# A change to a kernel

A Trainium2 kernel in Tile. Each change is traced through the code before it is run; then its result is given, and at the end why.

## The inputs

From the reference program:

~~~python
D_MODEL = 1024
BATCH = 1
SEQ = 1024
DEPTH = 1
PLE_DIM = 256
HEAD_DIM = 64
RWKV_HEADS = 8
RWKV_DIM = RWKV_HEADS * HEAD_DIM
DECAY_LORA = 64
ICLR_LORA = 64
GATE_LORA = 128
GN_EPS = 64e-5
ATTN_GROUPS = ((128, 1), (512, 4), (2048, 16))
HEADS_PER_GROUP = 4
ATTN_HEADS = HEADS_PER_GROUP * len(ATTN_GROUPS)
ATTN_DIM = ATTN_HEADS * HEAD_DIM
ATTN_OUT_DIM = HEADS_PER_GROUP * HEAD_DIM
BAND_BLOCK = 128
ROPE_THETA = 10000.0
NEG_INF = -1e30
D_FF = 2816
RMS_EPS = 1e-6
N_BRANCHES = 2
RWKV_COLS = 3 * RWKV_DIM + DECAY_LORA + ICLR_LORA + GATE_LORA
ATTN_COLS = 3 * ATTN_DIM
GATE_COLS = N_BRANCHES * D_MODEL
IN_COLS = RWKV_COLS + ATTN_COLS + GATE_COLS
kernel_name = 'hybrid_rwkv7_dilated_attn_macaron_block'
_first_inputs = setup_inputs
_narrow_inputs = setup_inputs
~~~

The reference program's inputs, by name, type and shape:

~~~text
x: float32 [1, 1024, 1024]
p: float32 [1, 1, 1024, 256]
positions: int32 [1, 1024]
ffn1_norm: float32 [1, 1024]
ffn1_w_gate: float32 [1, 1024, 2816]
ffn1_w_up: float32 [1, 1024, 2816]
ffn1_w_down: float32 [1, 2816, 1024]
mix_norm: float32 [1, 1024]
w_in: float32 [1, 1024, 6144]
rwkv_mu: float32 [1, 1792]
rwkv_w0: float32 [1, 512]
rwkv_w2: float32 [1, 64, 512]
rwkv_a0: float32 [1, 512]
rwkv_a2: float32 [1, 64, 512]
rwkv_g2: float32 [1, 128, 512]
rwkv_k_k: float32 [1, 512]
rwkv_k_a: float32 [1, 512]
rwkv_r_k: float32 [1, 8, 64]
rwkv_gn_w: float32 [1, 512]
rwkv_gn_b: float32 [1, 512]
q_norm: float32 [1, 64]
k_norm: float32 [1, 64]
w_br_rwkv: float32 [1, 512, 1024]
w_br_attn: float32 [1, 256, 1024]
w_out: float32 [1, 1024, 1024]
ffn2_norm: float32 [1, 1024]
ffn2_w_gate: float32 [1, 1024, 2816]
ffn2_w_up: float32 [1, 1024, 2816]
ffn2_w_down: float32 [1, 2816, 1024]
ple_norm: float32 [1, 1024]
ple_w_gate: float32 [1, 1024, 1024]
ple_w_proj: float32 [1, 256, 1024]
~~~

## The kernel

This version passes the check below. Parts that the changes do not touch are left out, as marked.

~~~python
from contextlib import ExitStack
import numpy as np
import concourse.bass as bass
import concourse.tile as tile
from concourse import mybir
from concourse._compat import with_exitstack
F32 = mybir.dt.float32
F32R = mybir.dt.float32r
I32 = mybir.dt.int32
AF = mybir.ActivationFunctionType
ALU = mybir.AluOpType
AX = mybir.AxisListType
PSUM = bass.MemoryType.PSUM
DRAM = bass.MemoryType.DRAM
P = 128
T = 1024
NT = 8
D = 1024
KB = 8
FF = 2816
NFB = FF // P
HALF = 512
RW = 512
# ... lines 24 to 26 left out
ATTN0 = 1792
GATE0 = 4096
# ... lines 29 to 31 left out
NFIRST = 11
# ... lines 33 to 40 left out
def _consts():
# ... lines 42 to 49 left out
    for blk in range(2):
        n1[((np.arange(P) % 64) // 16) == 2 * blk + 1, blk] = 1.0
# ... lines 52 to 76 left out
def take(g, n):
    for _ in range(n):
        try:
            yield next(g)
        except StopIteration:
            return
def chain(gs):
    for g in gs:
        yield from g
def later(cond, make):
    yield cond
    yield from make()
def weave(streams, until, burst=0.9):
# ... lines 90 to 96 left out
    while streams and not until():
# ... lines 98 to 103 left out
        if inside is not None:
# ... lines 105 to 118 left out
        except StopIteration:
            streams.remove(pick)
            inside = None if pick is inside else inside
# ... lines 122 to 125 left out
        if r[0]:
            hist.append((now, now + r[0], 1.0 if pick[0] == "F" else r[3] if len(r) > 3 else 0.3))
            del hist[:-64]
        now += r[0]
        wake[id(pick)] = now + r[1]
        if pick[0] == "F":
            inside = pick if len(r) > 2 and r[2] else None
            small = 0.0
        else:
            small += r[0]
# ... lines 136 to 142 stand in the diff
        self.gp = ctx.enter_context(self.pool("gp", space=PSUM))
    def pool(self, name, **kw):
        return self.tc.tile_pool(name=name, bufs=1, reuse_waits="tile", **kw)
    def gbank(self, n=HALF):
        return self.t(self.gp, [P, n], "g", bufs=2)
    def nm(self, s):
        self.n += 1
        return f"{s}_{self.n}"
    def t(self, pool, shape, tag, dt=F32, bufs=None):
        kw = {} if bufs is None else {"bufs": bufs}
        return pool.tile(shape, dt, tag=tag, name=self.nm(tag), **kw)
# ... lines 154 to 160 left out
    def setup_params(self, sp, pp):
        nc, a = self.nc, self.a
        rows = self.t(sp, [PC_ROWS, P], "prow")
        for nme, c0, n in (("ffn1_norm", PC_N1, 8), ("rwkv_mu", PC_MU, 14), ("rwkv_w0", PC_W0, 4), ("rwkv_a0", PC_A0, 4),
# ... lines 165 to 167 left out
            nc.sync.dma_start(rows[c0:c0 + n], a[nme].rearrange("(b p) -> b p", p=P))
# ... lines 169 to 172 left out
    def col(self, c0, j=0):
        return self.pc[:, c0 + j:c0 + j + 1]
# ... lines 175 to 189 left out
        nc.vector.tensor_scalar(out=yi, in0=yi, scalar1=-1, scalar2=0x5F3759DF, op0=ALU.mult, op1=ALU.add)
        for _ in range(3):
            nc.vector.tensor_tensor(out=u, in0=y, in1=y, op=ALU.mult)
            nc.vector.scalar_tensor_tensor(out=u, in0=u, scalar=-0.5, in1=v, op0=ALU.mult, op1=ALU.mult)
            nc.vector.scalar_tensor_tensor(out=y, in0=u, scalar=1.5, in1=y, op0=ALU.add, op1=ALU.mult)
        return y
    def split(self, dst, src, lo_eng=None, hi_scale=None):
        nc = self.nc
# ... lines 198 to 209 stand in the diff
        mm(ps, lhsT=l[0], rhs=r[0], start=first, stop=False)
        mm(ps, lhsT=l[0], rhs=r[1], start=False, stop=False)
        mm(ps, lhsT=l[1], rhs=r[0], start=False, stop=last)
    def norm_sq(self, x, i, sp, junk=None):
        if i % 4 == 0:
            self.ss = self.t(sp, [P, 64], "nss", bufs=2)[:, :4]
        sq = self.t(sp, [P, D], "nsq") if junk is None else junk()
        self.nc.scalar.activation(sq, x[i], AF.Square, accum_out=self.ss[:, i % 4:i % 4 + 1])
# ... lines 218 to 224 left out
    def hs(self, hT, kb, lo, n):
        t = hT[kb]
# ... lines 227 to 239 left out
    def xnorm(self, x, hf, ss, sp, out):
        nc = self.nc
        nc.vector.tensor_scalar(out=ss, in0=ss, scalar1=1.0 / D, scalar2=1e-6, op0=ALU.mult, op1=ALU.add)
        rs = self.rsqrt(sp, ss, "nrs")
        xn = []
        for i in range(4):
# ... lines 246 to 250 left out
            xn.append(xt)
        return xn
    def ntrans(self, xn, kb, pp, ps=None):
        if ps is None:
# ... lines 255 to 258 left out
    def forms_0(self, F, xn, gcol, nq, pp):
        V, A = self.nc.vector, self.nc.scalar
        F["B21"] = [self.f32_slot(F, f"f6{2 + q2}", [P, 2, HALF]) for q2 in range(2)]
        for q in range(4):
# ... lines 263 to 274 left out
            self.split(self.form(F, 4, q), t)
            yield
    def forms_1(self, F, xn, gcol, fw, sp, pp):
        V, A, G = self.nc.vector, self.nc.scalar, self.nc.gpsimd
        b12, b11, b22, b21 = [], [], [], F["B21"]
        for q2 in range(2):
            b11.append(self.t(sp, [P, 2, HALF], "act", bufs=3))
            for q in range(2):
                f = F[2][2 * q2 + q]
                G.tensor_tensor(out=b11[q2][:, q], in0=f[:, 0].bitcast(F32), in1=f[:, 1].bitcast(F32), op=ALU.add)
# ... lines 285 to 291 stand in the diff
            A.activation(b12[-1][:, q % 2], ps, AF.Copy, scale=g1)
            A.activation(b22[-1][:, q % 2], ps2, AF.Copy, scale=g2)
        yield
        flip = False
        def put(n, op, l, r):
            nonlocal flip
            for q2 in range(2):
                if op is None:
                    t = l[q2]
# ... lines 301 to 303 left out
                for q in range(2):
                    flip = not flip
                    self.split(self.form(F, n, 2 * q2 + q), t[:, q], lo_eng=V if flip else G)
        put(3, ALU.subtract, b12, b22)
# ... lines 308 to 314 left out
        put(6, ALU.add, b11, b12)
# ... lines 316 to 326 left out
    def st_slot(self):
        return self.t(self.wp, [P, 2, 1024], "wsp", dt=F32R, bufs=3).rearrange("p s (c f) -> p s c f", c=2)
    def st_mm(self, ps, op, f, first, last):
        X, c = op
# ... lines 331 to 342 left out
    def st_pre_ops(self, Rs, nq):
        G = self.nc.gpsimd
        out = []
        for R, tag in zip(Rs, ("nta", "ntb")):
# ... lines 347 to 349 left out
            self.split(X[:, :, 0], R[:, 3], lo_eng=G)
            self.split(X[:, :, 1], t, lo_eng=G)
            out.append({4: (X, 0), 2: (X, 1)})
        return out
    def ffn_up(self, wg, wu, F, R0, ops0, wr, nq, fw, sp, pp, actD, wd, forms):
        nc = self.nc
        V, A, G = nc.vector, nc.scalar, nc.gpsimd
        t0, t1 = slice(0, HALF), slice(HALF, T)
        class S:
            pass
        def state(w, acts):
            s = S()
            s.gate, s.act, s.done, s.first = w == 0, acts, {}, acts is None
            return s
        def use(s, f, ts, v, eng):
            a = s.act[f][:, ts]
            if s.gate:
# ... lines 367 to 379 left out
        def mul_new(n2):
            items = []
            for s, n, op in n2:
                s.done[n] = self.gbank() if n == 2 else bank(n)
                items.append((s.done[n], op[n], F[n]))
            self.st_mm_new(items)
        def temp(s, tag):
            if not s.gate:
                return self.t(sp, [P, HALF], tag)
            return self.t(nq, *{"m3": ([P, HALF], "nta"), "m1": ([P, HALF], "ntb"), "m14": ([P, D], "nsq")}[tag])[:, :HALF]
# ... lines 390 to 423 left out
        def new_acts():
            return [self.t(sp, [P, T], "act", bufs=3) for _ in range(2)]
# ... lines 426 to 440 left out
        def both(n):
            X = self.st_slot()
            if n == 3:
                for c in range(2):
                    self.split(X[:, :, c], R0[c][:, 0], lo_eng=G)
            else:
# ... lines 447 to 449 left out
                self.split(X, t, lo_eng=G)
# ... lines 451 to 469 left out
        def raw(i):
# ... lines 471 to 473 left out
        def x3(r):
            X = self.st_slot()
            self.split(X, r[:, 0:4:3], lo_eng=G)
            return {3: (X, 0), 4: (X, 1)}
        def x4(r):
# ... lines 479 to 481 left out
            self.split(X[:, :, 0], t, lo_eng=G)
            return {1: (X, 0)}
        def x1(r):
# ... lines 485 to 487 left out
            self.split(X, t, lo_eng=G)
            return {5: (X, 0), 2: (X, 1)}
        def x2(r):
# ... lines 491 to 493 left out
            self.split(X, t, lo_eng=G)
            return {6: (X, 0), 7: (X, 1)}
        raw(0)
        raw(1)
# ... lines 498 to 503 left out
        for i, (p, w) in enumerate(ms):
            nop = {}
            nr = R.get(2 * p + w + 1)
            def nxt(f):
                if nr is not None:
                    nop.update(f(nr))
                elif f in (x3, x1):
                    step = 0 if f is x3 else 1
# ... lines 512 to 517 left out
            nxt(x3)
            M1(s, op)
            nxt(x4)
# ... lines 521 to 523 left out
            nxt(x1)
            M7(s, op)
            M6(s, op)
            nxt(x2)
            raw(i + 2)
# ... lines 529 to 539 left out
    def down_aform(self, hp, n=None):
        self.nform = self.nform + 1 if n is None else n
        return self.t(hp, [P, 2, HALF], f"h{self.nform % 8}0", dt=F32R)
    def down_forms_53(self, hp, s, a, b, fives):
        V = self.nc.vector
        W = self.st_slot()
        V.tensor_tensor(out=s, in0=a[0], in1=a[1], op=ALU.add)
        X5, X3 = self.down_aform(hp, fives), self.down_aform(hp)
        self.split(X5, s)
        self.split(X3, a[0])
        V.tensor_tensor(out=b[0], in0=b[0], in1=b[1], op=ALU.subtract)
        self.split(W, b[2], lo_eng=self.nc.gpsimd)
# ... lines 552 to 556 left out
    def ffn_down(self, x, load_x, actD, wd, wr, hp, sp, pp, gcol, first, hT, hook, preload):
# ... lines 558 to 575 left out
        def load_b(g, b):
            p0 = per[g] * b
            n = min(per[g], NP - p0)
            R = self.t(wr, [P, 4, HALF], "wr", bufs=2)
            two = R.rearrange("p (q c) n -> p q (c n)", c=2)
            o = 2 * p0
            if g == 0:
                nc.sync.dma_start(R[:, :2 * n], wdb[o:o + 2 * n, :, HALF:].rearrange("c p n -> p c n"))
            elif g == 3:
                nc.sync.dma_start(R[:, :n], wdb[o:o + 2 * n - 1:2, :, 0:HALF].rearrange("c p n -> p c n"))
            else:
# ... lines 587 to 593 stand in the diff
                if g == 3:
                    bb[p] = (R[:, q],)
                else:
                    bb[p] = (R[:, 2 * q], R[:, 2 * q + 1], R[:, 2 * q:2 * q + 2])
                    if g == 1:
                        bb[p] += (W[:, q],)
        def load(g, b):
            if g == 0 and b % 2 == 0:
                load_a(0, 0, b // 2)
                load_a(0, 1, b // 2)
            if g == 1:
                load_a(1, 1, b)
            if g == 3:
                load_a(1, 0, b)
            load_b(g, b)
# ... lines 609 to 612 left out
        def forms(g, p):
# ... lines 614 to 618 left out
            W = self.st_slot()
            if g == 1:
# ... lines 621 to 623 left out
                self.split(X1, s)
                self.split(X4, a22)
                add(V, b[0], b[0], b[3], ALU.subtract)
                add(V, b[1], b[1], b[3])
                self.split(W, b[2], lo_eng=G)
# ... lines 629 to 638 left out
                add(V, b[0], b[0], b[1])
                s, t = a21, b[0]
            self.split(W[:, :, 0], s)
            self.split(W[:, :, 1], t, lo_eng=G)
            return {groups[g][0]: (W[:, :, 0], W[:, :, 1])}
        dest = {1: ((0, 0, 1), (1, 1, 1)), 2: ((1, 0, 1), (1, 1, -1)), 3: ((0, 1, 1), (1, 1, 1)), 4: ((0, 0, 1), (1, 0, 1)),
                5: ((0, 1, 1), (0, 0, -1)), 6: ((1, 1, -1),), 7: ((0, 0, 1),)}
        def drain(n, i, ps):
# ... lines 647 to 653 stand in the diff
            nonlocal nb
            if s >= len(steps):
                return
            g, p = steps[s]
            fs[s] = forms(g, p)
            if p % per[g] == 0:
                nb += 1
                if nb < len(batches):
                    load(*batches[nb])
# ... lines 663 to 665 left out
        load(0, 1)
        ps = {}
        for s, (g, p) in enumerate(steps):
            advance(s + LOOK)
            if (g, p) == (0, 2):
                load_x(range(NT))
            f = fs.pop(s)
            for n in groups[g]:
                l, r = f[n]
                for i in range(4):
# ... lines 676 to 679 left out
                    if p == NP - 1:
                        drain(n, i, ps.pop((n, i)))
                        if n in (7, 6):
                            self.norm_sq(x, i + (4 if n == 6 else 0), sp, junk)
            hook(g, p)
            if g == 3:
                if p == 0:
                    xt = [self.t(hp, [P, D], f"h{6 + q}1") for q in range(2)] + [self.t(sp, [P, D], f"x{q}n") for q in "ab"]
                    xn = self.xnorm(x, 0, self.ss, sp, lambda i: xt[i])
                elif 2 <= p < 10:
                    hT[p - 2][0] = self.half(hp, p - 2, 0)
                    self.norm_kb(xn, p - 2, gcol, hT[p - 2][0], self.gbank())
            if g == 4:
                preload(p)
        xt = [self.t(sp, [P, 2, D], t, bufs=3) for t in ("a1", "a2")]
        return self.xnorm(x, 1, self.ss, sp, lambda i: xt[i // 2][:, i % 2])
    def rwkv(self, hT, sp, pp, filler):
# ... lines 697 to 700 left out
        w_in = a["w_in"]
# ... lines 702 to 714 left out
        for hb in range(4):
            nc.vector.tensor_scalar(out=rki[:, hb], in0=c["ind2"], scalar1=self.col(PC_RK, hb), scalar2=None,
# ... lines 717 to 723 left out
        def zblock(blk, W, hf, dst):
            ps = self.gbank()
            for kb in range(KB):
                self.mm3(ps, (W[:, 0, kb], W[:, 1, kb]), self.hs(hT, kb, hf * HALF, HALF), kb == 0, kb == KB - 1)
                if kb < KB - 1:
                    yield 0.65, 0, True
            u = self.t(sp, [P, HALF + 1], "zu")
            mu = self.col(PC_MU, blk)
            if hf == 0:
                nc.gpsimd.memset(u[:, 0:1], 0.0)
            else:
                nc.scalar.activation(u[:, 0:1], carry[:, blk:blk + 1], AF.Copy)
            nc.scalar.activation(u[:, 1:], ps, AF.Copy, scale=mu)
            nc.vector.scalar_tensor_tensor(out=dst, in0=ps, scalar=omu[:, blk:blk + 1], in1=u[:, 0:HALF],
                                           op0=ALU.mult, op1=ALU.add)
# ... lines 739 to 744 stand in the diff
        sgd = self.t(sp, [P, T], "BK")
        g2 = self.t(sp, [P, RW], "Qn")
        nc.scalar.dma_start(g2, a["rwkv_g2"])
        gD = self.t(self.dp, [T, RW], "gD")
        Wl, Wg = zw(12), zw(13)
        for hf in range(2):
            d = lora[:, hf * HALF:(hf + 1) * HALF]
            run_all(zblock(12, Wl, hf, d))
# ... lines 753 to 757 left out
            for i in range(4 * hf, 4 * hf + 4):
# ... lines 759 to 762 left out
                nc.sync.dma_start(gD[i * P:(i + 1) * P], gs)
        yT = self.t(self.dp, [4, P, T], "yT")
        zt, st, gns = {}, {}, {}
        def zstage(u):
            hb, hf = u // 2, u % 2
            if hf == 0:
                fs = slice(hb * P, (hb + 1) * P)
                gn = self.t(sp, [P, 2, P], "gn", bufs=2)
                nc.scalar.dma_start(gn[:, 0], a["rwkv_gn_w"][fs].partition_broadcast(P))
# ... lines 772 to 778 stand in the diff
                   yT=yT, zt=zt, st=st, Sbd=Sbd, gns=gns)
        done = env["done"] = set()
        units = [(hb, hf) for hb in range(4) for hf in range(2)]
        def sa():
            for u, (hb, hf) in enumerate(units):
                yield lambda: ("z", u) in done and (u < 2 or ("b", u - 2) in done)
                yield from self.wkv_a(env, hb, hf, u)
                done.add(("a", u))
        def sb():
            for u, (hb, hf) in enumerate(units):
                yield lambda: ("a", u) in done and (u < 1 or ("c0", u - 1) in done)
                yield 0, 10
                yield from self.wkv_b(env, hb, hf, u)
                done.add(("b", u))
        def sc():
            for u, (hb, hf) in enumerate(units):
# ... lines 795 to 801 stand in the diff
                done.add(("z", u))
        weave([["B", sb()], ["C", sc()], ["A", sa()], ["F", sz()]] + filler, lambda: ("c", len(units) - 1) in done, BURST)
        return yT
    def wkv_a(self, env, hb, hf, u):
        nc = self.nc
        V, A, G, PE = nc.vector, nc.scalar, nc.gpsimd, nc.tensor
        ident = self.ident
        sp, pp, c = env["sp"], env["pp"], env["c"]
        lora, wl, hw0, ka2, rki, smask = (env[n] for n in ("lora", "wl", "hw0", "ka2", "rki", "smask"))
        fs = slice(hb * P, (hb + 1) * P)
        hsl = slice(hf * HALF, (hf + 1) * HALF)
        r, k, v = (env["zt"][x, hb, hf] for x in range(3))
# ... lines 814 to 818 left out
        sg = self.t(sp, [P, 8, 65], "sg")
        G.memset(sg[:, :, 0:1], 0.0)
        A.activation(sg[:, :, 1:65], c8(ps), AF.Tanh, scale=0.5, bias=hw0[:, hb:hb + 1])
        ta = self.t(sp, [P, HALF], "ta")
        A.activation(ta, ps2, AF.Tanh, scale=0.5, bias=hw0[:, 4 + hb:5 + hb])
# ... lines 824 to 828 left out
        kkc = self.col(PC_KK, hb)
# ... lines 830 to 842 left out
        A.activation(f, ta, AF.Identity, scale=ka2[:, 0, hb:hb + 1], bias=ka2[:, 1, hb:hb + 1])
# ... lines 844 to 873 left out
        for ii in range(2):
            psd = [self.t(pp, [P, 2, 2, P], "t1", bufs=4) for _ in range(2)]
            for i2 in range(2):
                i = 2 * ii + i2
                for e in range(2):
                    qsl = slice(1, 3) if e == 0 else slice(0, 4, 3)
                    for h in range(2):
                        hr = slice(64 * h, 64 * h + 64)
# ... lines 882 to 892 left out
        ur = (slice(64, 128), slice(0, 64))
        qc = slice(0, 64)
# ... lines 895 to 898 left out
        at = self.t(sp, [64, 16, 16], "at")
        aDf = aD.rearrange("e m s t -> (e m) s t")
        for b in range(4):
            bs = slice(16 * b, 16 * b + 16)
            nc.sync.dma_start(at[bs], aDf[:, bs, bs])
        X = self.t(sp, [64, 2, 16, 16], "X")
# ... lines 905 to 929 left out
        for i in range(4):
            PE.matmul(psb[:, 2 * i:2 * i + 2], lhsT=rk[:, i * P:(i + 1) * P], rhs=rki[:, hb], start=True, stop=True)
# ... lines 932 to 953 left out
        TT = self.t(sp, [P, 2, 8, 64], "TT")
# ... lines 955 to 960 left out
        env["st"][hb, hf] = (QR, BKn, UV, SC, TT, PC, bon)
    def wkv_b(self, env, hb, hf, u):
# ... lines 963 to 965 left out
        sp, pp = env["sp"], env["pp"]
        N1, n1m, gD, yT = (env[n] for n in ("N1", "n1m", "gD", "yT"))
        gn = env["gns"][hb]
        QR, BKn, UV, SC, TT, PC, bon = env["st"][hb, hf]
        fs = slice(hb * P, (hb + 1) * P)
        hsl = slice(hf * HALF, (hf + 1) * HALF)
        ur = (slice(64, 128), slice(0, 64))
        vr = (slice(0, 64), slice(64, 128))
        qc, rc = slice(0, 64), slice(64, 128)
# ... lines 975 to 1028 left out
        for m in range(8):
            for e in range(2):
                r0 = slice(ur[e].start, ur[e].start + 32)
# ... lines 1032 to 1034 left out
        for r0 in (slice(0, 32), slice(64, 96)):
# ... lines 1036 to 1065 left out
        for i in range(4):
            for e in range(2):
# ... lines 1068 to 1077 left out
                for h in range(2):
                    hr = slice(64 * h, 64 * h + 64)
# ... lines 1080 to 1082 left out
        for i in range(4):
            for h in range(2):
                hr = slice(64 * h, 64 * h + 64)
# ... lines 1086 to 1088 left out
        for i in range(4):
            for h in range(2):
                hr = slice(64 * h, 64 * h + 64)
# ... lines 1092 to 1094 left out
        env["st"][hb, hf] = (psy, UV, bon)
    def wkv_c(self, env, hb, hf, u):
# ... lines 1097 to 1099 left out
        sp, pp = env["sp"], env["pp"]
        gD, yT = env["gD"], env["yT"]
        gn = env["gns"][hb]
        psy, UV, bon = env["st"][hb, hf]
        fs = slice(hb * P, (hb + 1) * P)
        hsl = slice(hf * HALF, (hf + 1) * HALF)
        vr = (slice(0, 64), slice(64, 128))
        gs = self.t(sp, [P, HALF], "gsl", bufs=1)
        nc.sync.dma_start(gs.rearrange("p (i f) -> p i f", i=4), gD[hsl, fs].rearrange("(i p) f -> p i f", p=P))
        hs_ = lambda t: t.rearrange("p (i h s) -> p i h s", i=4, h=2)
        i4 = lambda t: t.rearrange("p (i f) -> p i f", i=4)
        st = self.t(self.cp, [P, 4, 2], "gst")
# ... lines 1112 to 1119 left out
        env["done"].add(("c0", u))
# ... lines 1121 to 1126 left out
        V.tensor_scalar(out=var, in0=var, scalar1=1.0 / 64, scalar2=64e-5, op0=ALU.mult, op1=ALU.add)
        yield 0, 1.0
        rs_ = self.rsqrt(sp, var, "grs")
        yield 0, 2.0
        V.tensor_tensor(out=hs_(yc), in0=hs_(yc), in1=bc(rs_), op=ALU.mult)
        G.tensor_tensor(out=i4(yc), in0=i4(yc), in1=gn[:, 0:1].to_broadcast([P, 4, P]), op=ALU.mult)
        G.tensor_tensor(out=i4(yc), in0=i4(yc), in1=gn[:, 1:2].to_broadcast([P, 4, P]), op=ALU.add)
        for e in range(2):
            G.tensor_tensor(out=hs_(sq)[vr[e]], in0=UV[vr[e], :, e].rearrange("p i (h s) -> p i h s", h=2),
                            in1=bc(bon)[vr[e]], op=ALU.mult)
        G.tensor_tensor(out=yc, in0=yc, in1=sq, op=ALU.add)
        yield 0, 8.0
        V.tensor_tensor(out=yc, in0=yc, in1=gs, op=ALU.mult)
        pst = self.t(pp, [P, HALF], "t1", bufs=4)
        for i in range(4):
            PE.transpose(pst[:, i * P:(i + 1) * P], yc[:, i * P:(i + 1) * P], ident)
        yo = self.t(sp, [P, HALF], "ysq")
        A.activation(yo, pst, AF.Copy)
        nc.sync.dma_start(yT[hb, :, hsl], yo)
        yield 0.43, 0
    def gate_w(self, b, *to):
        c0 = GATE0 + b * P
        return self.wchunk(self.a["w_in"][:, c0:c0 + P].rearrange("(k p) n -> p k n", p=P), KB, *to)
    def gate(self, hT, W, b, hf, gD, st, more):
        ps = self.gbank()
        for kb in range(KB):
            self.mm3(ps, (W[:, 0, kb], W[:, 1, kb]), self.hs(hT, kb, hf * HALF, HALF), kb == 0, kb == KB - 1)
            if kb < KB - 1:
                yield 0.65, 0, True
        self.nc.scalar.activation(st, ps, AF.Tanh, scale=0.5)
        self.nc.sync.dma_start(gD[b, :, hf * HALF:(hf + 1) * HALF], st)
        yield 0.65, 0, more
    def gates(self, hT, sp, gD, blocks):
        for b in blocks:
            W = self.gate_w(b)
# ... lines 1162 to 1167 stand in the diff
        pi = self.t(self.hp, [P, NT], "pi", dt=I32)
        A.dma_start(pi, a["positions"].rearrange("(i p) -> p i", p=P))
        pf = self.t(self.hp, [P, NT], "pf")
        V.tensor_copy(pf, pi)
        tmp = ta.rearrange("p (q i f) -> p q i f", q=4, i=NT)
        yield
        ang, kf, sn, cs = (tmp[:, q] for q in range(4))
        V.tensor_tensor(out=ang, in0=pf[:, :, None].to_broadcast([P, NT, 32]),
                        in1=self.invf[:, None].to_broadcast([P, NT, 32]), op=ALU.mult)
# ... lines 1177 to 1198 left out
        self.ropeD = self.t(self.dp, [2, 2, P, NT, 64], "ropeD")
        for qk, (nme, sc) in enumerate((("q_norm", 0.125), ("k_norm", 1.0))):
# ... lines 1201 to 1205 left out
            bc = lambda t: t[:, None].to_broadcast([P, NT, 32])
            ct, st = (tb[:, w * HALF:(w + 1) * HALF].rearrange("p (i f) -> p i f", i=NT) for w in range(2))
# ... lines 1208 to 1214 left out
    def qkv_weights(self, g, x):
        c0 = ATTN0 + 768 * x + 256 * g
        return [self.wchunk(self.a["w_in"][b * 512:(b + 1) * 512, c0:c0 + 256].rearrange("(k p) n -> p k n", p=P), 4)
                for b in range(2)]
    def qkv_tile(self, hT, W, tok, dst, more):
        ps = self.gbank(256)
        for kb in range(KB):
            w = W[kb // 4]
            t = hT[kb][tok.start // HALF]
            tk = slice(tok.start % HALF, tok.start % HALF + tok.stop - tok.start, tok.step)
            self.mm3(ps, (t[:, 0, tk], t[:, 1, tk]), (w[:, 0, kb % 4], w[:, 1, kb % 4]), kb == 0, kb == KB - 1)
            if kb % 2 and kb < KB - 1:
# ... lines 1227 to 1240 stand in the diff
            for x in range(2):
                yield lambda: g == 1 and x == 0 or ("post", g - 1 + x, 1 - x, 1) in done
                W = self.qkv_weights(g, x)
                for hf in range(2):
                    raw = self.t(sp, [P, 4, 4, 64], "raw", bufs=2)
                    for i in range(4):
                        o = hf * HALF + i * P
                        yield from self.qkv_tile(hT, W, slice(o, o + P), raw[:, i].rearrange("p h d -> p (h d)"),
                                                 hf == 0 or i < 3)
                    env["raw"][g, x, hf] = raw
            W = self.qkv_weights(g, 2)
            if g == 1:
                vt = env["v"][g] = self.t(sp1, [P, NT, 256], "vt", bufs=2)
            for j in range(NT):
                if g == 1:
                    o = 512 * (j % 2) + j // 2
                    yield from self.qkv_tile(hT, W, slice(o, o + 509, 4), vt[:, j], False)
                    done.add(("v", g, j))
                else:
                    st = self.t(env["mx"], [P, HALF], "gst2", bufs=2)[:, 0:256]
                    yield from self.qkv_tile(hT, W, slice(j * P, (j + 1) * P), st, False)
                    self.nc.sync.dma_start(vD[j * P:(j + 1) * P], st)
            if g == 2:
                yield lambda: ("core", 0) in done
                vt = env["v"][g] = self.t(sp1, [P, NT, 256], "vt", bufs=2)
                self.nc.sync.dma_start(vt, vD.rearrange("(p j) f -> p j f", j=NT))
                for j in range(NT):
                    done.add(("v", g, j))
        done.add("gemm")
    def qk_post(self, sp, sp1, pp, rawD, env):
# ... lines 1271 to 1273 left out
        for g in range(NG):
            yield lambda: g < 2 or ("core", g - 2) in done
            tr = [self.t(sp, [P, 2, T], f"qkT{qk}", bufs=2) for qk in range(2)]
            for n in range(4):
                qk, hf = (n % 2, n // 2) if g == 0 else (n // 2, n % 2)
                Ct, St = self.rt[qk]
                if g == 0:
                    raw = self.t(sp1, [P, T], f"ot{n % 2}").rearrange("p (i h d) -> p i h d", i=4, h=4)
                    nc.sync.dma_start(raw.rearrange("p i h d -> p i (h d)"), rawD[qk, :, hf * 4:hf * 4 + 4])
                else:
                    yield lambda: (g, qk, hf) in env["raw"]
                    raw = env["raw"][g, qk, hf]
                yield 0, 0.6
                isl = slice(hf * 4, hf * 4 + 4)
# ... lines 1288 to 1290 left out
                A.activation(sq, raw, AF.Square)
                t1 = self.t(sp, [P, 4, 4, 64], "rt1", bufs=2)
                G.tensor_tensor(out=t1, in0=raw, in1=bc(Ct, 0, 64), op=ALU.mult)
# ... lines 1294 to 1299 left out
                V.tensor_tensor(out=t2[:, :, :, 0:32], in0=raw[:, :, :, 32:64], in1=bc(St, 0, 32), op=ALU.mult)
                V.tensor_tensor(out=t2[:, :, :, 32:64], in0=raw[:, :, :, 0:32], in1=bc(St, 32, 32), op=ALU.mult)
# ... lines 1302 to 1323 left out
    def unperm(self, dst, src, g, b):
        A = self.nc.scalar
        if g == 0:
            A.activation(dst[:, b * HALF:(b + 1) * HALF], src, AF.Copy)
        elif g == 1:
            d = dst.rearrange("p (h l r) -> p r h l", h=2, r=4)
            s4 = src.rearrange("p (r h l) -> p r h l", r=2, h=2)
            for r in range(2):
                A.activation(d[:, 2 * b + r], s4[:, r], AF.Copy)
        else:
            d = dst.rearrange("p (m j) -> p j m", j=8)
            A.activation(d[:, 4 * b:4 * b + 4], src.rearrange("p (j m) -> p j m", j=4), AF.Copy)
    def attn_core(self, sp, sp1, pp, cm, oD, stD, env):
# ... lines 1337 to 1347 left out
        for g in range(NG):
# ... lines 1349 to 1351 left out
            st = self.t(sp, [P, NT, 2, 4], "ast", bufs=2)
            nks, k0s, Ss = {}, {}, {}
            def scores(j):
# ... lines 1355 to 1361 left out
                for pr in range(2):
                    for h in range(2):
                        hr = slice(64 * h, 64 * h + 64)
# ... lines 1365 to 1379 left out
            for j in range(NT):
# ... lines 1381 to 1391 left out
                if j + 1 < NT:
# ... lines 1393 to 1396 left out
                if j == NT - 1:
# ... lines 1398 to 1409 left out
                if j == 3:
                    ot = [self.t(sp1, [P, T], f"ot{pr}") for pr in range(2)]
# ... lines 1412 to 1418 left out
    def attn_combine(self, sp, oD, stD, fD, dst, out):
# ... lines 1420 to 1447 left out
        for hf in range(2):
            hsl = slice(hf * HALF, (hf + 1) * HALF)
            for pr in range(2):
# ... lines 1451 to 1459 left out
                V.tensor_tensor(out=o[:, 0], in0=o[:, 0], in1=o[:, 2], op=ALU.add)
                self.split(dst[pr][:, :, hsl], o[:, 0])
                yield 0, 4
            out["ya", hf] = True
    def branch_r(self, h2, yT, gateD, mx, out, ready):
        nc, a = self.nc, self.a
        yield ready
        wc = lambda q: self.wchunk(a["w_br_rwkv"][:, q * 256:(q + 1) * 256].rearrange("(k p) n -> p k n", p=P), 4)
# ... lines 1468 to 1481 stand in the diff
        for b in range(KB):
            if b == 2:
                W.append(wc(3))
            nxt = tanh(b + 1) if b < KB - 1 else None
            w = W[b // 2][:, :, :, (b % 2) * P:(b % 2) * P + P]
            for hf in range(2):
                hsl = slice(hf * HALF, (hf + 1) * HALF)
                ps = self.gbank()
                for kb in range(4):
# ... lines 1491 to 1496 left out
            th = nxt
        out["br"] = True
    def merge_a(self, ya, h2, gateD, wr, out, op):
# ... lines 1500 to 1502 left out
        mT = out["mT"] = [[None, None] for _ in range(KB)]
# ... lines 1504 to 1506 left out
        def finish():
            b, hf, s = last
            mT[b][hf] = self.half(h2, b, hf)
            self.split(mT[b][hf], s)
            if b == KB - 1:
                out["mT", hf] = True
        for hf in range(2):
            hsl = slice(hf * HALF, (hf + 1) * HALF)
            yield lambda: ("ya", hf) in out and "br" in out
            for b in range(KB):
# ... lines 1517 to 1526 left out
                s = th if b == KB - 1 else rp
# ... lines 1528 to 1531 left out
                if hf == 0 and b % 2:
                    out["W"].append(self.wcol(a["w_out"], 0, b // 2, op, "wo", 4))
# ... lines 1534 to 1536 left out
    def out_early(self, mT, pp, out):
        yield lambda: ("mT", 0) in out
        W = out["W"]
        for i in range(3):
            ps = self.t(pp, [P, HALF], "dn", bufs=3)
            for kb in range(KB):
                w = W[kb // 2][:, :, kb % 2]
                self.mm3(ps, self.hs(mT, kb, i * P, P), (w[:, 0], w[:, 1]), kb == 0, kb == KB - 1)
# ... lines 1545 to 1550 left out
    def out_proj(self, mT, x, W, early, sp, pp, ready):
        nc = self.nc
        w_out = self.a["w_out"]
        W = [W, []]
        for n in range(2):
            ns = slice(n * HALF, (n + 1) * HALF)
            for i in range(NT):
                if n == 0 and i in early:
                    ps = early[i]
                else:
                    ps = self.t(pp, [P, HALF], "dn", bufs=3)
                    for kb in range(KB):
                        w = W[n][kb // 2][:, :, kb % 2]
                        self.mm3(ps, self.hs(mT, kb, i * P, P), (w[:, 0], w[:, 1]), kb == 0, kb == KB - 1)
                nc.vector.scalar_tensor_tensor(out=x[i][:, ns], in0=ps, scalar=0.5, in1=x[i][:, ns], op0=ALU.mult,
                                               op1=ALU.add)
                if n == 0 and 1 <= i < 4:
                    W[1].append(self.wcol(w_out, 1, i - 1))
                elif n == 0 and i == NT - 1:
                    W[1].append(self.wcol(w_out, 1, 3, sp, "wo", 4))
                if n == 1:
                    ready(i)
    def ple_proj(self, sp, pp, ppD):
        nc, a = self.nc, self.a
        pn, pT = [], []
        def load(hf):
            t = self.t(sp, [P, 4, 256], "pn", bufs=2)
            nc.sync.dma_start(t, a["p"][hf * HALF:(hf + 1) * HALF].rearrange("(i p) f -> p i f", p=P))
            pn.append(t)
        load(0)
# ... lines 1581 to 1583 left out
        load(1)
        yield
        for hf in range(2):
            pT = self.t(sp, [P, 2, 2, HALF], "pT", dt=F32R, bufs=2)
            for kb in range(2):
# ... lines 1589 to 1591 left out
                self.split(pT[:, kb], ps)
            yield
            for i in range(4):
                ts_ = slice(i * P, (i + 1) * P)
                st = self.t(sp, [P, D], "pst", bufs=2)
# ... lines 1597 to 1606 left out
    def ple(self, hT, x, ppD, out, W, xn, hp, wr, sp, pp):
        nc = self.nc
        V, A = nc.vector, nc.scalar
        W = {0: W}
        for n in range(2):
            ns = slice(n * HALF, (n + 1) * HALF)
            for i in range(NT):
                ts_ = slice(i * P, (i + 1) * P)
# ... lines 1615 to 1617 left out
                for kb in range(KB):
                    if n == 0 and i == 3:
                        hT[kb][1] = self.half(hp, kb, 1)
                        self.norm_kb(xn, kb, PC_NP, hT[kb][1], self.gbank())
                    w = W[n][kb // 2][:, :, kb % 2]
                    self.mm3(ps, self.hs(hT, kb, i * P, P), (w[:, 0], w[:, 1]), kb == 0, kb == KB - 1)
                sg = self.t(sp, [P, HALF], "ws", bufs=2)
                A.activation(sg, ps, AF.Sigmoid)
                V.tensor_tensor(out=sg, in0=sg, in1=pw, op=ALU.mult)
                V.tensor_tensor(out=sg, in0=sg, in1=x[i][:, ns], op=ALU.add)
                nc.sync.dma_start(out[ts_, ns], sg)
                if n == 0 and i == 2:
                    W[1] = [self.wcol(self.a["ple_w_gate"], 1, q, *((wr, "wr", 2) if q == 3 else ())) for q in range(4)]
# ... lines 1631 to 1642 stand in the diff
            D_["y"] = self.rwkv(hT, sp, pp, filler)
        with self.pool("as1") as sp1, self.pool("as2", side="right") as sp, self.pool("app", space=PSUM) as pp:
            cm = self.consts(sp, "cst_a")
            self.rt = []
            for qk in range(2):
                tt = [self.t(sp, [P, NT, 64], f"rope{qk}{w}") for w in range(2)]
                for w in range(2):
                    nc.scalar.dma_start(tt[w], self.ropeD[qk, w])
                self.rt.append(tt)
            env = dict(done=done, raw={}, qk={}, v={}, mx=mx)
            weave(filler, lambda: "raw0" in done)
            vt = self.t(sp1, [P, NT, 256], "vt", bufs=2)
            nc.scalar.dma_start(vt, D_["raw"][2])
            env["v"][0] = vt
            out = {}
            br = ["F", self.branch_r(hp, D_["y"], D_["gate"], mx, out, lambda: "gemm" in done and "gates" in done)]
            weave([["B", self.attn_core(sp, sp1, pp, cm, D_["o"], D_["st"], env)],
                   ["C", self.qk_post(sp, sp1, pp, D_["raw"], env)],
                   ["F", self.qkv_gemm(hT, sp, sp1, env, D_["v"])]] + filler + [br],
                  lambda: ("core", NG - 1) in done and "gates" in done)
        return out, br
    def merged(self, h2, D_, out, br, wr, op, pp):
        out["early"], out["mT"] = {}, None
        with self.pool("mg", side="right") as sp1, self.pool("cb") as sp:
            ya = [self.t(sp1, [P, 2, T], f"ya{pr}", dt=F32R) for pr in range(2)]
            weave([["C", self.attn_combine(sp, D_["o"], D_["st"], D_["f"], ya, out)],
                   ["F", self.merge_a(ya, h2, D_["gate"], wr, out, op)], br,
                   ["F", later(lambda: out["mT"] is not None and ("mT", 0) in out, lambda: self.out_early(out["mT"], pp, out))]],
# ... lines 1671 to 1673 left out
def kernel_body(ctx, tc, a, out):
# ... lines 1675 to 1677 left out
    xD = [k.t(k.dp, [T, D], f"xD{q}") for q in range(2)]
    ppD = k.t(k.dp, [T, D], "ppD")
    actD = [k.t(k.dp, [NFB, P, T], f"actD{q}") for q in range(2)]
    def x_slots(fb):
        return [k.t(fb, [P, D], f"f7{i}") for i in range(4)] + [k.t(fb, [P, D], f"f1{i}") for i in range(4)]
    def rows(i):
        return slice(i * P, (i + 1) * P)
# ... lines 1685 to 1689 left out
    with k.pool("fb", side="right") as fb, k.pool("f1p", space=PSUM) as pp, k.pool("nq") as nq:
        F = {"pools": (hp, fb)}
        x = x_slots(fb)
        wg, wu = a["ffn1_w_gate"], a["ffn1_w_up"]
        with k.pool("p0") as sp:
# ... lines 1695 to 1700 left out
            for i in range(4, NT):
# ... lines 1702 to 1706 left out
            run_all(take(pg, PGA))
            for q, _ in enumerate(k.forms_0(F, xn, PC_N1, nq, pp)):
                run_all(take(pg, PGB))
# ... lines 1710 to 1716 left out
    D_ = {n: k.t(k.dp, s, n) for n, s in (
        ("gate", [16, P, T]), ("raw", [3, P, NT, 256]), ("o", [NG, 2, P, T]), ("st", [2 * NG, 4, T]), ("f", [NG, 4, T]), ("v", [T, 256]))}
    hT = [[None, None] for _ in range(KB)]
    with k.pool("fd") as sp, k.pool("f1q", space=PSUM) as pp:
        x = [k.t(sp, [P, D], f"x{i}") for i in range(NT)]
        W = []
# ... lines 1723 to 1725 left out
        rope = k.rope(sp, k.t(sp, [P, D], "xan"), k.t(sp, [P, D], "xbn"))
        def hook(g, p):
            if g < 2:
                run_all(take(rope, 1))
        def preload(p):
            if p in (5, 6, 9):
                W.append(k.gate_w(len(W), sp, "a2" if p == 6 else "a1", 3))
        xn = k.ffn_down(x, load_x, actD[0], a["ffn1_w_down"], wr, hp, sp, pp, PC_NM, raws, hT, hook, preload)
        gate = lambda b, hf: k.gate(hT, W[b], b, hf, D_["gate"], k.t(sp, [P, HALF], "ws", bufs=2), False)
        run_all(gate(0, 0))
        run_all(gate(1, 0))
        last = gate(2, 0)
        for kb in range(KB):
            hT[kb][1] = k.half(hp, kb, 1)
            k.norm_kb(xn, kb, PC_NM, hT[kb][1], k.t(pp, [P, HALF], "dn", bufs=6))
            next(last)
        run_all(last)
        for b in range(3):
            run_all(gate(b, 1))
        for i in range(NT):
            nc.sync.dma_start(xD[0][rows(i)], x[i])
    wrs.close()
    with k.pool("mx", side="right") as mx:
        out_, br = k.mixer(hT, D_, 3, hp, mx)
# ... lines 1750 to 1754 left out
        mT = k.merged(hp, D_, out_, br, wr, op, pp)
    wg, wu = a["ffn2_w_gate"], a["ffn2_w_up"]
    with ExitStack() as up:
        fb = up.enter_context(k.pool("fb2", side="right"))
        F = {"pools": (hp, fb)}
        x = x_slots(fb)
        for i in range(NT):
            nc.sync.dma_start(x[i], xD[0][rows(i)])
        st = {}
        def ready(i):
            k.norm_sq(x, i, nq)
            st[i // 4] = k.ss
            nc.scalar.dma_start(xD[1][rows(i)], x[i])
            if i == 3:
                st["R"] = [k.st_raw(w, 0, wr) for w in (wg, wu)]
            if i == 3:
# ... lines 1771 to 1777 stand in the diff
                next(st["f"])
            if i == 7:
                st["xn"] = k.xnorm(x, 1, st[1], nq, lambda i: k.t(fb, [P, D], f"f7{i}"))
                run_all(st["f"])
                st["ops"] = k.st_pre_ops(st["R"], nq)
        k.out_proj(mT, x, out_["W"], out_["early"], op, pp, ready)
        ops.close()
        with k.pool("fw2") as fw, k.pool("fu2") as sp:
# ... lines 1786 to 1788 left out
    with k.pool("fd2") as sp, k.pool("f2q", space=PSUM) as pp:
        x = [k.t(sp, [P, D], f"x{i}") for i in range(NT)]
        hT = [[None, None] for _ in range(KB)]
        W = []
# ... lines 1793 to 1795 left out
        def preload(p):
            if p in (5, 6, 9, 10):
                W.append(k.wcol(a["ple_w_gate"], 0, len(W), sp, "a1" if p % 4 == 1 else "a2", 3))
        xn = k.ffn_down(x, load_x, actD[1], a["ffn2_w_down"], wr, hp, sp, pp, PC_NP, raws, hT, lambda g, p: None, preload)
        k.ple(hT, x, ppD, out, W, xn, hp, wr, sp, pp)
    wrs.close()
    hps.close()
_SHAPES = {
    "x": (T, D), "p": (T, 256), "positions": (T,),
    "ffn1_norm": (D,), "ffn1_w_gate": (D, FF), "ffn1_w_up": (D, FF), "ffn1_w_down": (FF, D),
    "mix_norm": (D,), "w_in": (D, 6144),
# ... lines 1807 to 1809 left out
    "w_br_rwkv": (RW, D), "w_br_attn": (256, D), "w_out": (D, D),
    "ffn2_norm": (D,), "ffn2_w_gate": (D, FF), "ffn2_w_up": (D, FF), "ffn2_w_down": (FF, D),
    "ple_norm": (D,), "ple_w_gate": (D, D), "ple_w_proj": (256, D),
}
def kernel(**inputs):
    import concourse.bacc as bacc
    from concourse.bass_utils import run_bass_kernel_spmd
# ... lines 1817 to 1823 left out
    out = nc.dram_tensor("out", (T, D), F32, kind="ExternalOutput").ap()
# ... lines 1825 to 1827 left out
    return np.asarray(r.results[0]["out"]).reshape(1, T, D)
~~~

## The check

Each version is built for the chip and then run in the instruction-level simulator with its race detector on. The run must end, and the outputs must be finite and agree with the reference within bounds. A version can fail by a data race, a semaphore race, a deadlock, NaN or inf, wrong values, a read of memory that it has not written, or a refusal by the build. The simulator fills memory that was never written with NaN and refuses most reads of bytes that still belong to an earlier tile. Tile gives a tile its slot at its first write; tiles of one tag take their slots in the order in which the code first writes them, while other ready work may be reordered; a deadlock over slots is found when the kernel is built. The race detector takes semaphore waits and drains, with what follows from them, as order. Queue order serves between TensorE's matmuls and transposes, except in the row-tile case below; on another engine it does not order a compute instruction's write after an earlier compute instruction's read, whatever the distance. It also counts as data races, when nothing orders them, two engines on one PSUM bank and 32-partition quadrant, reads included; two matmuls from different row tiles of one tiling mode into one bank and quadrant; and two Pool instructions in which different Q7 cores both read or both write the same 16 partitions, the cores being counted from each operand's start partition. A wait on an engine's compute instruction covers its earlier compute instructions. Most reads of SBUF or PSUM bytes last written under another tensor's name are refused, padding included.

## Change 1, to the kernel above

~~~diff
--- before.py
+++ after.py
@@ -136,7 +136,7 @@
 class K:
     def __init__(self, ctx, tc, a):
         self.ctx, self.tc, self.nc, self.a = ctx, tc, tc.nc, a
-        self.n = 0
+        self.n, self.wq = 0, 1
         self.cp = ctx.enter_context(self.pool("cp"))
         self.wp = ctx.enter_context(self.pool("wp"))
         self.dp = ctx.enter_context(tc.tile_pool(name="dp", bufs=1, space=DRAM))
@@ -198,12 +198,20 @@
         nc.scalar.activation(dst[:, 0], src, AF.Copy)
         (lo_eng or nc.vector).tensor_tensor(out=dst[:, 1], in0=src, in1=dst[:, 0].bitcast(F32), op=ALU.subtract)
     def wchunk(self, src, kdim, pool=None, tag="wsp", bufs=3):
-        nc = self.nc
+        return self.wsplit(self.wload(src, kdim), pool, tag, bufs)
+    def wst(self, q=None):
+        if q is None:
+            q = self.wq = 1 - self.wq
+        return self.t(self.wp, [P, 1024], f"wst{q}")
+    def wload(self, src, kdim, q=None):
         n = kdim * src.shape[-1]
-        st = self.t(self.wp, [P, 1024], "wst", bufs=2)
-        nc.sync.dma_start(st[:, :n].rearrange("p (k n) -> p k n", k=kdim), src)
+        st = self.wst(q)
+        self.nc.sync.dma_start(st[:, :n].rearrange("p (k n) -> p k n", k=kdim), src)
+        return st, kdim, n
+    def wsplit(self, load, pool=None, tag="wsp", bufs=3):
+        st, kdim, n = load
         sp = self.t(pool or self.wp, [P, 2, 1024], tag, dt=F32R, bufs=bufs)
-        self.split(sp[:, :, :n], st[:, :n], lo_eng=nc.gpsimd)
+        self.split(sp[:, :, :n], st[:, :n], lo_eng=self.nc.gpsimd)
         return sp[:, :, :n].rearrange("p s (k n) -> p s k n", k=kdim)
     def mm3(self, ps, l, r, first, last):
         mm = self.nc.tensor.matmul
@@ -285,7 +293,7 @@
         for q in range(4):
             g1, g2 = self.col(gcol, q), self.col(gcol, 4 + q)
             if q % 2 == 0:
-                b12.append(self.t(self.wp, [P, 1024], "wst", bufs=2).rearrange("p (q f) -> p q f", q=2))
+                b12.append(self.wst().rearrange("p (q f) -> p q f", q=2))
                 b22.append(self.f32_slot(F, f"f6{q // 2}", [P, 2, HALF]))
             ps = self.ntrans(xn, q, pp)
             ps2 = self.ntrans(xn, 4 + q, pp)
@@ -587,7 +595,7 @@
                 o1 = o + (g != 4)
                 nc.sync.dma_start(two[:, :n], wdb[o1:o1 + 2 * n - 1:2].rearrange("c p n -> p c n"))
             if g == 1:
-                W = self.t(self.wp, [P, 1024], "wst", bufs=2).rearrange("p (q n) -> p q n", q=2)
+                W = self.wst().rearrange("p (q n) -> p q n", q=2)
                 nc.sync.dma_start(W[:, :n], wdb[o:o + 2 * n - 1:2, :, 0:HALF].rearrange("c p n -> p c n"))
             for q in range(n):
                 p = p0 + q
@@ -647,7 +655,7 @@
             for th, c, sg in dest[n]:
                 xs = x[4 * th + i][:, c * HALF:(c + 1) * HALF]
                 V.scalar_tensor_tensor(out=xs, in0=ps, scalar=0.5 * sg, in1=xs, op0=ALU.mult, op1=ALU.add)
-        junk = lambda: self.t(self.wp, [P, D], "wst", bufs=2)
+        junk = lambda: self.wst()
         fs = first[2]
         nb = 1
         def advance(s):
@@ -739,6 +747,8 @@
             if hf == 0:
                 nc.scalar.activation(carry[:, blk:blk + 1], u[:, HALF:HALF + 1], AF.Copy)
             yield 0.65, 0
+        def zload(blk):
+            return self.wload(w_in[:, blk * P:(blk + 1) * P].rearrange("(k p) n -> p k n", p=P), KB, 0)
         def zw(blk):
             return self.wchunk(w_in[:, blk * P:(blk + 1) * P].rearrange("(k p) n -> p k n", p=P), KB)
         lora = self.t(sp, [P, T], "lora")
@@ -772,7 +782,10 @@
                 nc.scalar.dma_start(gn[:, 1], a["rwkv_gn_b"][fs].partition_broadcast(P))
                 gns[hb] = gn
             for x in (1, 0, 2):
-                W = zw(4 * x + hb)
+                W = self.wsplit(nextz.pop(), sp, "wz", 1)
+                if zorder:
+                    nextz.append(zload(zorder.pop(0)))
+                yield 0, 2.5
                 d = zt[x, hb, hf] = self.t(sp, [P, HALF], f"z{x}{hf}")
                 yield from zblock(4 * x + hb, W, hf, d)
         env = dict(c=c, smask=smask, n1m=n1m, rki=rki, ka2=ka2, hw0=hw0, wl=wl, gD=gD, N1=N1, lora=lora, sp=sp, pp=pp,
@@ -795,7 +808,10 @@
                 yield lambda: ("b", u) in done
                 yield from self.wkv_c(env, hb, hf, u)
                 done.add(("c", u))
+        zorder = [4 * x + hb for hb, hf in units for x in (1, 0, 2)]
+        nextz = []
         def sz():
+            nextz.append(zload(zorder.pop(0)))
             for u in range(8):
                 yield lambda: u < 2 or ("az", u - 2) in done
                 yield from zstage(u)
@@ -1162,6 +1178,35 @@
             for hf in range(2):
                 st = self.t(sp, [P, HALF], "gst2", bufs=2)
                 yield from self.gate(hT, W, b, hf, gD, st, hf == 0)
+    def fill(self, hT, sp, gD, rawD, blocks):
+        w_in = self.a["w_in"]
+        gsrc = lambda b: (w_in[:, GATE0 + b * P:GATE0 + (b + 1) * P].rearrange("(k p) n -> p k n", p=P), KB)
+        qsrc = lambda x, b: (w_in[b * 512:(b + 1) * 512, ATTN0 + 768 * x:ATTN0 + 768 * x + 256]
+                             .rearrange("(k p) n -> p k n", p=P), 4)
+        srcs = [gsrc(b) for b in blocks] + [qsrc(x, b) for x in range(3) for b in range(2)]
+        load = lambda: self.wload(*srcs.pop(0), 1) if srcs else None
+        W = self.wsplit(load())
+        raw = load()
+        for b in blocks:
+            for hf in range(2):
+                st = self.t(sp, [P, HALF], "gst2", bufs=2)
+                for n, r in enumerate(self.gate(hT, W, b, hf, gD, st, hf == 0)):
+                    yield r
+                    if hf and n == 1:
+                        nxt, raw = self.wsplit(raw), load()
+            W = nxt
+        W = [W, self.wsplit(raw)]
+        raw = load()
+        for x in range(3):
+            for i in range(NT):
+                st = self.t(sp, [P, HALF], "gst2", bufs=2)
+                yield from self.qkv_tile(hT, W, slice(i * P, (i + 1) * P), st[:, 0:256], True)
+                self.nc.sync.dma_start(rawD[x, :, i], st[:, 0:256])
+                if i == 3 and x < 2:
+                    nxt, raw = self.wsplit(raw), load()
+            if x < 2:
+                W, raw = [nxt, self.wsplit(raw)], load()
+            yield 0, 0
     def rope(self, sp, ta, tb):
         nc, a = self.nc, self.a
         V, A = nc.vector, nc.scalar
@@ -1227,14 +1272,6 @@
                 yield 0.65, 0, True
         self.nc.scalar.activation(dst, ps, AF.Copy)
         yield 0.65, 0, more
-    def qkv_first(self, hT, sp, rawD):
-        for x in range(3):
-            W = self.qkv_weights(0, x)
-            for i in range(NT):
-                st = self.t(sp, [P, HALF], "gst2", bufs=2)
-                yield from self.qkv_tile(hT, W, slice(i * P, (i + 1) * P), st[:, 0:256], True)
-                self.nc.sync.dma_start(rawD[x, :, i], st[:, 0:256])
-            yield 0, 0
     def qkv_gemm(self, hT, sp, sp1, env, vD):
         done = env["done"]
         for g in range(1, NG):
@@ -1468,14 +1505,14 @@
         W = [wc(q) for q in range(3)]
         yr = []
         for hb in range(4):
-            st = self.t(self.wp, [P, T], "wst", bufs=2)
+            st = self.wst()
             nc.sync.dma_start(st, yT[hb])
             yr.append([self.half(h2, hb, hf) for hf in range(2)])
             for hf in range(2):
                 self.split(yr[hb][hf], st[:, hf * HALF:(hf + 1) * HALF])
         rp = out["rp"] = [[self.t(h2, [P, 2, HALF], f"h{4 + q}{hf}") for hf in range(2)] for q in range(4)]
         def tanh(b):
-            t = self.t(self.wp, [P, T], "wst", bufs=2)
+            t = self.wst()
             nc.sync.dma_start(t, gateD[b])
             return t
         th = tanh(0)
@@ -1631,12 +1668,10 @@
     def mixer(self, hT, D_, gates0, hp, mx):
         nc = self.nc
         done = set()
-        gates = self.gates(hT, mx, D_["gate"], range(gates0, 16))
         def fill():
-            yield from take(gates, max(NFIRST - gates0, 0) * 16)
-            yield from self.qkv_first(hT, mx, D_["raw"])
+            yield from self.fill(hT, mx, D_["gate"], D_["raw"], range(gates0, NFIRST))
             done.add("raw0")
-            yield from gates
+            yield from self.gates(hT, mx, D_["gate"], range(NFIRST, 16))
             done.add("gates")
         filler = [["F", fill()]]
         with self.pool("rsp") as sp, self.pool("rpp", space=PSUM) as pp:
@@ -1771,7 +1806,7 @@
                 def slot(i):
                     if i < 2:
                         return k.t(fb, [P, D], f"f6{i}")
-                    return k.t(k.wp, [P, D], "wst", bufs=2)
+                    return k.wst()
                 xn = k.xnorm(x, 0, st[0], nq, slot)
                 st["f"] = k.forms_0(F, xn, PC_N2, nq, pp)
             if 5 <= i < 7:
~~~

### Trace

1. Hunks, in order.
   - K gains `wq = 1`.
   - `wchunk` becomes `wload` (wp tag `wst0` or `wst1`, DMA on sync) plus `wsplit` (ScalarE copy, Pool subtract).
   - `forms_1`, `load_b`, `junk`, `branch_r` and `slot` take `self.wst()` in place of tag "wst" with bufs=2.
   - `rwkv` gains `zload` (q=0), lists `zorder` and `nextz`, tag "wz" in `rsp` with one slot, and a `yield 0, 2.5`.
   - `fill` is new (q=1, gates 3..10 and then group 0 qkv). `qkv_first` goes, and `mixer` is rewired.

2. Space. "wst" held 2 slots x 4096 bytes. `wst0` and `wst1` hold one slot each (the pool default is `bufs=1`), so wp is unchanged. "wz" is 2 x 1024 x 4 = 8192 bytes per partition, new in `rsp`. The Trainium skill gives about 208 KiB usable per partition. The other tiles of `rsp` are partly left out, so the total cannot be formed.

3. `wst` parity. `wq` starts at 1, so the first call gives 0, the next 1, and so on. Explicit q leaves `wq` alone. Each caller asks for at most [P, 1024] fp32: `junk` is [P, D] with D = 1024, `b12` is rearranged to 2 x 512, and T is 1024. Shapes agree.

4. Does any caller hold two tiles and land both on one parity, with a cycle? `forms_1` takes `b12` at q = 0 and q = 2 with no yield inside that loop, and no printed wst call lies between: slots differ. `slot(2)` and `slot(3)` follow each other in `xnorm`, so slots differ, and `out_proj` calls `wcol` only for n == 0 while `ready` runs for n == 1. In `load_b`, batch b+1 is loaded after the first `forms` of batch b. Were the parity ever equal, the new DMA would wait for readers of batch b, and those do not need batch b+1.

5. `branch_r`: tanh(0) in slot s, tanh(1) in 1-s. At b = 2, th is tanh(2), `wc(3)` takes the opposite slot, and `tanh(3)` takes the slot of tanh(2). That load waits for the b = 2 readers, which use W[1], th and `ps`. None of these depends on tanh(3) or on `wc(3)`. A stall, not a cycle.

6. z indices. `units` runs (0,0), (0,1), (1,0) ... (3,1). `zorder` is 4, 0, 8, 4, 0, 8, 5, 1, 9 ..., 24 entries. `zstage(0)` wants 4x+hb for x = 1, 0, 2: 4, 0, 8. `zstage(2)` wants 5, 1, 9. Equal. `sz` loads one before the loop. Each trip pops one and loads the next: 1 + 23 = 24 loads for 24 pops. On the last trip `zorder` is empty and nothing is loaded. `nextz` never holds more than one, so `pop()` takes the right one. `zorder` and `nextz` are assigned before `weave` runs `sz`, so the closures are bound.

7. z dependencies. The load of k+1 into `wst0` waits for both split reads of k, issued just before. The split of k+1 into "wz" waits for the matmuls of `zblock` k. Those need "wz" k and a `g` bank, both earlier in code. No cycle among z alone. `zblock` reads `W[:, 0, kb]` from a `[P, 2, 8, 128]` view, as `zw` gave.

8. `fill` counts. `gates0` is 3, blocks are 3..10: 8 gate sources plus 6 qkv sources, 14. Start: W = src 0, raw = src 1. Block 3, hf = 1, n = 1: `nxt` = src 1, raw = src 2. Block 7: `nxt` = src 5. Block 10: `nxt` = src 8 (x=0, b=0), raw = src 9. Then W = [8, 9], raw = 10. x=0, i=3: `nxt` = 10, raw = 11, then W = [10, 11], raw = 12. x=1: 12 and 13, then `load()` gives None. x=2 uses both and splits nothing. `gate` yields 7 times inside plus once, so n == 1 is reached. Order x, b matches `qkv_weights(0, x)`: b*512 rows, ATTN0 + 768x columns.

9. "wsp" has three slots. Gate phase: W and `nxt`, two. qkv phase: W pair and `nxt`, three. The split at the end of x reuses a slot of the old pair, whose matmuls are already in code. z weights left "wsp", so nothing else printed in the woven part competes for it. `Wl` and `Wg` were used through `run_all` before.

10. Loads held across yields: the z one in `wst0`, the fill one in `wst1`. Does a third user break in during `rwkv`? `self.gates(..., range(NFIRST, 16))` calls `gate_w`, then `wchunk`, then `wst()`, alternately 0 and 1, once "raw0" is done. Suppose that happens at the new `yield 0, 2.5`. Its `wst0` DMA waits for z load k+1 to be released by split k+1. That waits for "wz", thus for `zblock` k. The `g` tile of `zblock` k is first written after the gate's, and the gate matmul needs the blocked weights. This is a cycle, so the question is whether fill ends before `sz`.

11. Times by the generators' own figures: fill is 8 x 16 x 0.65 = 83 for gates, plus 24 tiles x 4 x 0.65 = 62, together 145. z is 24 x 8 x 0.65 = 125. `sz` ends after ("az", 5), near three quarters of the eight units, while the A, B and C streams also consume time. So 270 of F work would have to fit before the last z. The explicit `weave(filler, lambda: "raw0" in done)` after `rwkv` shows raw0 is expected to be open when `rwkv` ends. Yield figures of the wkv streams and the body of `weave` are left out, so this stays possible, not shown. If `sz` is already finished, `wst0` holds no pending z load and gates are safe.

12. Correction to the worry of step 10 for the longer waits at `("az", u - 2)`: there the matmuls holding "wz" are already in code. Split k+1 is ready work that can go ahead of the blocked gate, so only the short yields around a z block matter.

13. Races and legality. The split uses ScalarE and Pool on SBUF only. `wload` is a plain sync DMA of fp32 to fp32. `wsplit` reads just `:n`, and n = 1024 for every new load, so no unwritten bytes are read. Waits come from Tile, slot reuse included. PSUM tags are unchanged.

14. Weighing. Indices, counts, shapes and slot cycles close on printed lines. What remains is the gates stream meeting a pending z load in `wst0`, a deadlock if reached, and 8 KiB more in `rsp`. The riskiest new access is the z load kept in `wst0` across yields. It is closed by fill naming slot 1 in `self.wload(*srcs.pop(0), 1)` as long as raw0 comes after the last z. The forecast is a pass.

Verdict before the run: it passes the check (chance of passing: 73 in 100).

### Result

The version deadlocked.

~~~text
DeadlockException: Deadlock detected!
Tile wst1_1442_9534 (needed by I-9535, InstDMACopy from kernel.py::209) is waiting for a slot of tag 'wst1' of pool 'wp' (bufs=1); all of that tag's slots are held by wst1_1389_9108.
Tile zu_1408_9237 (needed by I-9238, InstMemset from kernel.py::741) is waiting for a slot of tag 'zu' of pool 'rsp' (bufs=1); all of that tag's slots are held by zu_1385_9095.
Tile wst0_1341_8879 (needed by I-8880, InstDMACopy from kernel.py::209) is waiting for a slot of tag 'wst0' of pool 'wp' (bufs=1); all of that tag's slots are held by wst0_1340_8877.
Tile sg_1523_9972 (needed by I-9973, InstMemset from kernel.py::836) is waiting for a slot of tag 'sg' of pool 'rsp' (bufs=1); all of that tag's slots are held by sg_1438_9522.
Tile wz_1387_9103 (needed by I-9104, InstActivation from kernel.py::198) is waiting for a slot of tag 'wz' of pool 'rsp' (bufs=1); all of that tag's slots are held by wz_1339_8874.
Tile X_1570_10281 (needed by I-10282, InstMemset from kernel.py::922) is waiting for a slot of tag 'X' of pool 'rsp' (bufs=1); all of that tag's slots are held by X_1477_9731.
Tile TT_1616_10520 (needed by I-10521, InstMemset from kernel.py::971) is waiting for a slot of tag 'TT' of pool 'rsp' (bufs=1); all of that tag's slots are held by TT_1514_9916.
Tile gsl_1702_11066 (needed by I-11067, InstDMACopy from kernel.py::1124) is waiting for a slot of tag 'gsl' of pool 'rsp' (bufs=1); all of that tag's slots are held by gsl_1601_10470.
If the tiles on a line above must be live at the same time, raise bufs= for their tag or give some of them another tag.
  line 1860, in kernel: with tile.TileContext(nc) as tc:
~~~

## Trying a fix

Step 10 found it: wst0_1341 is the load of `gate_w` in `gates`, taken straight after z load wst0_1340. That load needs wz_1387, which waits for wz_1339, hence for the z block behind the gate. The gates after raw0 must name slot 1, as `fill` does.

~~~diff
--- before.py
+++ after.py
@@ -1175,5 +1175,6 @@
     def gates(self, hT, sp, gD, blocks):
         for b in blocks:
-            W = self.gate_w(b)
+            c0 = GATE0 + b * P
+            W = self.wsplit(self.wload(self.a["w_in"][:, c0:c0 + P].rearrange("(k p) n -> p k n", p=P), KB, 1))
             for hf in range(2):
                 st = self.t(sp, [P, HALF], "gst2", bufs=2)
~~~

Every filler load in the woven part now uses `wst1` and is split before a later load of that tag, so only z loads touch `wst0`. The source, the view and the "wsp" slots stay as they were, and no space is added. Five fewer flips of `wq` only exchange the two names for later callers. A race or a fault in left-out lines that the deadlock hid remains possible, but the wait cycle itself is broken. Chance of passing: 86 in 100.

The patched version passed the check.

The pass confirms that the printed cycle is gone; the patched version was not run on a chip. It cures the fault for the check. It gives up the alternation of the five late gate weight loads between `wst0` and `wst1`, even after `rwkv`, where no z load is pending; z prefetch and `fill` stay. "only z loads touch `wst0`" holds for the weave inside `rwkv`: later `qkv_weights` may take that slot. No other printed caller takes `wst0` while a z load is pending.

## Why change 1 failed

The deciding rule stands in the section on the check: tiles of one tag are first written in code order, and a tile gets its slot at its first write. A "g" tile of the z block that comes behind the gate's in code therefore cannot go first. Before the change, `zw` loaded and split together, so no z load lay unsplit across a yield.

On a chip. The build stops while the instructions are being ordered, so no program exists and nothing reaches a chip.

The trace in hindsight. Step 10 built the right cycle, down to `yield 0, 2.5` and the "g" order. Step 11 then let it go. Its totals recount correctly (83 + 62 = 145, and 125), but they cannot support the conclusion.

`sz` is held by `("az", u - 2) in done`, so `fill` may get time between z stages. The messages show that it was done before the last z block, since `wst0_1341` stands in the middle of the z loads, and no printed line orders "raw0" after that block. The line `weave(filler, lambda: "raw0" in done)` proves nothing: it is a guard that also holds when "raw0" is already done.

Step 14 rested the pass on "as long as raw0 comes after the last z", a condition that no printed line imposes. The code did show the asymmetry: `fill` passes q=1, `zload` passes q=0, and `gates`, in the same filler, passed none. Step 12 was right to narrow the danger to the short yields around a z block, and the new one there is such an opening for the gate.

To carry over. When a load is moved ahead of its split across a yield, list every caller that can take a slot of its tag while the load is pending, defaults included. Accept safety from lines that order them, or from lines that show that the pending split can go ahead of the blocked caller, not from estimated work times.
